# A change to a kernel

A Trainium2 kernel in raw Bass for eight cores. Each change is traced through the code before it is run; then its result is given, and at the end why.

## The inputs

From the reference program:

~~~python
D_MODEL = 1024
BATCH = 8
SEQ = 4096
DEPTH = 1
HEAD_DIM = 64
GRID_W = 64
NA_HEADS = 8
NA_WIN_ROWS = 8
NA_WIN_COLS = 16
NA_QBLOCK_COLS = 16
NA_KBLOCK_COLS = 32
DIL_GROUPS = ((128, 1), (512, 4), (2048, 16))
DIL_HEADS_PER_GROUP = 4
DIL_HEADS = DIL_HEADS_PER_GROUP * len(DIL_GROUPS)
NA_WIDTH = NA_HEADS * HEAD_DIM
DIL_WIDTH = DIL_HEADS * HEAD_DIM
DIL_OUT_WIDTH = DIL_HEADS_PER_GROUP * HEAD_DIM
IN_WIDTHS = (NA_WIDTH, NA_WIDTH, NA_WIDTH, DIL_WIDTH, DIL_WIDTH, DIL_WIDTH, D_MODEL, D_MODEL)
IN_WIDTH = sum(IN_WIDTHS)
D_FF = 4 * D_MODEL
PLE_DIM = 256
ROPE_THETA = 10000.0
RMS_EPS = 1e-6
NEG_INF = -1e30
def setup_inputs(seed: int = 0) -> dict:
    key = jax.random.key(seed)
    ks = jax.random.split(key, 20)
    f32 = jnp.float32
    def nrm(k, shape, fan_in):
        return jax.random.normal(k, shape, f32) * (fan_in ** -0.5)
    def gain(k, shape):
        return 1.0 + 0.01 * jax.random.normal(k, shape, f32)
    return {
        "x": jax.random.normal(ks[0], (BATCH, SEQ, D_MODEL), f32),
        "p": jax.random.normal(ks[1], (DEPTH, BATCH, SEQ, PLE_DIM), f32),
        "positions": (jnp.arange(SEQ, dtype=jnp.int32)[None, :]
                      + jax.random.randint(ks[2], (BATCH, 1), 0, 1024, dtype=jnp.int32)),
        "g_mix": gain(ks[3], (DEPTH, D_MODEL)),
        "w_in": nrm(ks[4], (DEPTH, D_MODEL, IN_WIDTH), D_MODEL),
        "rpb": 0.02 * jax.random.normal(ks[5], (DEPTH, NA_HEADS, 2 * NA_WIN_ROWS - 1, 2 * NA_WIN_COLS - 1), f32),
        "w_branch_na": nrm(ks[6], (DEPTH, NA_WIDTH, D_MODEL), NA_WIDTH),
        "w_branch_dil": nrm(ks[7], (DEPTH, DIL_OUT_WIDTH, D_MODEL), DIL_OUT_WIDTH),
        "w_out": nrm(ks[8], (DEPTH, D_MODEL, D_MODEL), D_MODEL),
        "g_mlp": gain(ks[9], (DEPTH, D_MODEL)),
        "w_up": nrm(ks[10], (DEPTH, D_MODEL, D_FF), D_MODEL),
        "w_down": nrm(ks[11], (DEPTH, D_FF, D_MODEL), D_FF),
        "g_ple": gain(ks[12], (DEPTH, D_MODEL)),
        "w_ple_gate": nrm(ks[13], (DEPTH, D_MODEL, D_MODEL), D_MODEL),
        "w_ple_proj": nrm(ks[14], (DEPTH, PLE_DIM, D_MODEL), PLE_DIM),
        "g_final": gain(ks[15], (D_MODEL,)),
    }
~~~

## The kernel

This version passes the check below. Parts that the changes do not touch are left out, as marked.

~~~python
import numpy as np
import ml_dtypes
from contextlib import ExitStack
import concourse.bass as bass
import concourse.mybir as mybir
from concourse.bass_utils import run_bass_kernel_spmd
F32 = mybir.dt.float32
BF16 = mybir.dt.bfloat16
I32 = mybir.dt.int32
ALU = mybir.AluOpType
AF = mybir.ActivationFunctionType
SEQ = 4096
D = 1024
NT = SEQ // 128
NEG = -30000.0
PI_SAFE = 3.1415925
TWO_PI = 6.283185307179586
# ... lines 18 to 37 stand in the diff
    def up(self, *keys, by=1):
        self.n += by
        for k in keys:
            self.at[k] = (self.handle, self.n)
        return self.handle
class Waiter:
    def __init__(self, e, at):
        self.e, self.at, self.seen = e, at, {}
    def wait_ge(self, *key):
        if key not in self.at:
            return
        sem, n = self.at[key]
        if self.seen.get(sem.num, 0) < n:
            self.e.wait_ge(sem, n)
            self.seen[sem.num] = n
class Ring:
    def __init__(self, name, count, at):
        self.name, self.count, self.at, self.n, self.last = name, count, at, 0, {}
    def take(self, w, *value):
        i = self.n % self.count
        self.n += 1
        if i in self.last:
            w.wait_ge("free", self.name, *self.last[i])
        self.last[i] = value
        self.at["held", self.name, value] = i
        return i
    def held(self, *value):
        return self.at.get(("held", self.name, value), 0)
# ... lines 66 to 68 left out
def _prep_shared(inp):
    f32 = np.float32
    w_in = np.asarray(inp["w_in"][0], f32)
    sh = {}
# ... lines 73 to 79 stand in the diff
            wD[3 * P + k] = w_in[:, np.concatenate(half)].reshape(8, 128, 256).transpose(1, 0, 2)
            wDV[3 * P + k] = w_in[:, 3072 + 64 * h0 + np.arange(128)].reshape(8, 128, 128).transpose(1, 0, 2)
    sh["wD"] = wD.reshape(6, 128, 8 * 256)
    sh["wDV"] = wDV.reshape(6, 128, 8 * 128)
    wN = np.empty((4, 128, 8, 256), f32)
    for pi in range(4):
        cols = np.concatenate([128 * pi + np.arange(128), 512 + 128 * pi + np.arange(128)])
# ... lines 87 to 115 left out
    for i in range(4):
        kc = (8 + 16 * i + np.arange(16)) % 64 if i < 3 else np.concatenate([np.arange(8), np.arange(56, 64)])
        qc = 16 * i + np.arange(32) if i < 3 else np.concatenate([np.arange(16), np.arange(48, 64)])
        cs = np.clip(qc - 8, 0, 48)[None, :]
# ... lines 120 to 133 left out
    half = 32
    invf = (f32(10000.0) ** (-(np.arange(half, dtype=f32)) / f32(half))).astype(f32)
    cst = np.zeros((128, 4), f32)
    cst[:, 0] = invf[np.arange(128) % 32]
    sh["cst"] = cst
    p = np.arange(128)[:, None]
# ... lines 140 to 146 stand in the diff
    first = {"G": 0, "U": 4, "D": 12, "W": 20, "P": 22}
    count = {"G": 4, "U": 8, "D": 8, "W": 2, "P": 2}
    parts = [("G", 0), ("W", 0)]
    for g in range(NG):
        parts += [("G", g + 1), ("U", g), ("D", g), ("W", g + 1), ("P", g)] if g + 1 < NG else [("U", g), ("D", g), ("P", g)]
# ... lines 152 to 172 left out
def dil_pieces(g, n, hs):
    bps = SEQ // DILS[g] // 128
    if bps == 2:
        return 64, 384, [(0, 4 * n + 2 * hs, 256 * hs, 192), (192, 4 * n + 2 * hs + 1, 256 * hs + 64, 192)]
    if hs == 0:
        if 4 * n % bps == 0:
# ... lines 179 to 189 stand in the diff
def spread(ap, d, n):
    if d == 1:
        return ap[:, 512 * n:512 * n + 512]
    if d == 4:
        return ap.rearrange("p (j r) -> p r j", r=4)[:, n // 2, 512 * (n % 2):512 * (n % 2) + 512]
    return ap.rearrange("p (j r) -> p r j", r=16)[:, 2 * n:2 * n + 2, :]
def build_program(at):
    nc = bass.Bass("TRN2", target_bir_lowering=False)
    def din(name, shape, dt):
        return nc.dram_tensor(name, list(shape), dt, kind="ExternalInput").ap()
    x_d = din("x", [SEQ, D], F32)
    p_d = din("p", [256, SEQ], F32)
# ... lines 202 to 208 stand in the diff
    wNV_d = din("wNV", [128, 4096], F32)
    wS_d = din("wS", [N_LOADS, 128, 4096], F32)
    wA_d = din("wA", [128, 4096], F32)
    wB_d = din("wB", [128, 2048], F32)
    wPP_d = din("wPP", [128, 2048], F32)
# ... lines 214 to 221 left out
    cs_d = nc.dram_tensor("cs_keep", [2, 4, 4, 32, 2, 512], F32).ap()
    order = slot_order()
    slot_no = {(p, g, i): l for l, (p, g, i, _) in enumerate(order)}
    with ExitStack() as es:
        def sb(stack, name, shape, dt):
            return stack.enter_context(nc.sbuf_tensor("s_" + name, list(shape), dt))
        def sem(name):
            return Sem(es.enter_context(nc.semaphore(name)), at)
        banks = [es.enter_context(nc.psum_tensor(f"bank{i}", [128, 512], F32)) for i in range(8)]
        cst = sb(es, "cst", [128, 4], F32)
# ... lines 232 to 244 stand in the diff
                bias0 = sb(phn, "bias0", [128, 2, 4, NA_TAB], F32)
                wv = sb(phn, "wv", [128, 8, 512], BF16)
                vst = [sb(phn, f"vst{i}", [128, 4, 4, 192], BF16) for i in range(2)]
                aTb = [sb(phn, f"aTb{i}", [128, 8, 128], BF16) for i in range(6)]
                with ExitStack() as phb:
# ... lines 250 to 261 left out
                vv = [sb(phn, f"vv{i}", [128, 4, 192], BF16) for i in range(6)]
                with ExitStack() as pha:
                    posi = [sb(pha, f"posi{i}", [128, 512], I32) for i in range(2)]
                    kf = sb(pha, "kf", [128, 512], F32)
                    ki = sb(pha, "ki", [128, 512], I32)
                bz = [sb(phn, f"bz{i}", [128, 2, 480], F32) for i in range(2)]
                osb = [[sb(phn, f"osb{hi}_{i}", [128, 512], F32) for i in range(2)] for hi in range(2)]
# ... lines 269 to 274 stand in the diff
                for i in range(2):
                    qd.append(sb(phd, f"qd{i}", [128, SEQ], BF16))
                    kd.append(sb(phd, f"kd{i}", [128, SEQ], BF16))
                vd = [sb(phd, f"vd{i}", [128, 4, 192], BF16) for i in range(6)]
                wdv = [sb(phd, f"wdv{i}", [128, 8, 128], BF16) for i in range(2)]
                acc = [sb(phd, f"acc{i}", [128, SEQ], F32) for i in range(2)]
# ... lines 281 to 303 left out
        const_in = sem("const_in")
        gmix_in = sem("gmix_in")
        dmask_in = sem("dmask_in")
        pos_in = [sem(f"pos_in{i}") for i in range(2)]
        x_in = [sem(f"x_in{i}") for i in range(8)]
        wqk_in = [sem(f"wqk_in{i}") for i in range(2)]
        wv_in = sem("wv_in")
        bias0_in = sem("bias0_in")
        bias_in = [sem(f"bias_in{i}") for i in range(2)]
        v_out = [sem(f"v_out{i}") for i in range(2)]
        vv_in = [sem(f"vv_in{i}") for i in range(6)]
        yst_out = [sem(f"yst_out{i}") for i in range(2)]
# ... lines 316 to 322 stand in the diff
        slot_in = [sem(f"slot_in{i}") for i in range(NSLOT)]
        conv_in = [sem(f"conv_in{i}") for i in range(2)]
        aT_out = sem("aT_out")
        aTg_in = sem("aTg_in")
        yg_in = sem("yg_in")
        pT_in = [sem(f"pT_in{i}") for i in range(2)]
        cT_in = [sem(f"cT_in{i}") for i in range(3)]
        h_in = [sem(f"h_in{i}") for i in range(2)]
        grow_in = sem("grow_in")
        out_done = sem("out_done")
        pe_done = sem("pe_done")
        act_done = sem("act_done")
        dve_done = sem("dve_done")
        pool_done = sem("pool_done")
        sc = Ring("sc", 3, at)
        ob = Ring("ob", 3, at)
        pj = Ring("pj", 2, at)
        anr = Ring("an", 2, at)
        kr = Ring("k", 6, at)
        qr = Ring("q", 5, at)
# ... lines 343 to 352 stand in the diff
        SC, OB, PJ = 0, 3, 6
        def t_ring(t):
            return (OB, ob) if t < 20 else (PJ, pj)
        def v_ring(n):
            return (SC, sc) if n < 3 else (PJ, pj)
        ps = Ring("ps", 8, at)
# ... lines 359 to 364 stand in the diff
            e = nc.sync
            w = Waiter(e, at)
            def load_norm_x(t):
                if t < NT:
                    i = x_buf(t)
                    w.wait_ge("free", "x", x_last(t))
                    e.dma_start(out=xall[i][:], in_=x_d[t * 128:(t + 1) * 128, :]).then_inc(x_in[i].up(("x", t), by=16), 16)
            def keep_aT(f):
                for j in range(4):
                    w.wait_ge("aT", 4 * f + j)
                e.dma_start(out=aT_d[f], in_=aT[:, :, f * 512:(f + 1) * 512]).then_inc(aT_out.up(("aT_kept", f), by=16), 16)
            def load_pos(half):
                e.dma_start(out=posi[half][:], in_=pos_d[half]).then_inc(pos_in[half].up(("pos", half), by=16), 16)
            def keep_cs(half, tab):
                w.wait_ge("cso", half, tab)
                e.dma_start(out=cs_d[half].rearrange("r q f a j -> (q f) r a j")[:, :, tab, :],
                            in_=(rc, ang)[tab][half][:, :].unsqueeze(1).broadcast_to([128, 4, 512])).then_inc(
# ... lines 382 to 398 left out
            def load_v(c):
# ... lines 400 to 402 left out
                e.dma_start(out=vv[i][:, :, :], in_=v_d[p, n].rearrange("p (i f) -> p i f", i=4)).then_inc(vv_in[i].up(("vv", c), by=16), 16)
            def keep_y(*value):
                if value[0] == "na":
                    ft, n = divmod(value[1], 8)
                else:
                    _, P, _, n = unit(value[1])
                    ft = 4 + P
                i = ysr.held(*value)
                w.wait_ge("y", *value, 0)
                w.wait_ge("y", *value, 1)
                e.dma_start(out=y_d[n][:, ft, :], in_=yst[i][:]).then_inc(yst_out[i].up(("free", "yst") + value, by=16), 16)
# ... lines 414 to 442 stand in the diff
            for t in range(1, 8):
                load_norm_x(t)
                if t == 2:
                    e.dma_start(out=cst[:], in_=cst_d[:, :]).then_inc(const_in.up(("const",), by=16), 16)
                    load_pos(0)
            load_pos(1)
            for m in range(N_NA + NLAG + 1):
# ... lines 450 to 466 left out
                if m == 28:
                    w.wait_ge("cs_kept")
                    e.dma_start(out=dmask[:], in_=dmask_d[:, :]).then_inc(dmask_in.up(("dmask",), by=16), 16)
# ... lines 470 to 475 left out
                if m >= NLAG + 2:
                    keep_y("na", m - NLAG - 2)
                if m in (N_NA - 2, N_NA - 1):
                    load_cs(m - N_NA + 2)
# ... lines 480 to 487 stand in the diff
                    w.wait_ge("conv", 0 if order[l][3] < 8 else 1)
                    e.dma_start(out=slots[l % NSLOT][:], in_=wSb_d[order[l][3]]).then_inc(
                        slot_in[l % NSLOT].up(("slot", l), by=16), 16)
            def load_a(g):
                w.wait_ge("gates_end", g - 1)
                w.wait_ge("aT_kept", NG - 1)
                e.dma_start(out=aTg[:], in_=aT_d[g]).then_inc(aTg_in.up(("aTg", g), by=16), 16)
            def load_y(g):
                w.wait_ge("gates_end", g - 1)
                e.dma_start(out=yg[:], in_=y_d[g]).then_inc(yg_in.up(("yg", g), by=16), 16)
            def load_x(g):
                w.wait_ge("out", g - 2)
                e.dma_start(out=hh[g % 2][:], in_=x_d[g * 512:(g + 1) * 512, :].rearrange("(t p) n -> p t n", p=128)).then_inc(
                    h_in[g % 2].up(("x_h", g), by=16), 16)
            def store_out(g):
                for tt in range(4):
                    w.wait_ge("final", g, tt)
                    t = 4 * g + tt
# ... lines 506 to 514 stand in the diff
                    for part in range(2):
                        for half in range(2):
                            w.wait_ge("qkd", N_DIL // 8 - 1, part, half)
                    for l in range(4):
                        load_slot(l)
                if dc == N_DIL + DLAG - 2:
                    w.wait_ge("dprojV", N_DIL - 1)
                    w.wait_ge("g0_end")
                    load_a(0)
                    for k in range(40, 42):
                        w.wait_ge("free", "yst", "dil", k)
# ... lines 526 to 532 left out
            for dc in range(N_DIL - 2, N_DIL):
                w.wait_ge("free", "yst", "dil", dc)
            e.dma_start(out=grow[:], in_=grows_d[1:4, :].partition_broadcast(128)).then_inc(grow_in.up(("grow",), by=16), 16)
# ... lines 536 to 548 left out
        def pool_program():
# ... lines 550 to 565 left out
            def scale_y(value, src):
# ... lines 567 to 570 left out
                for hi in range(2):
                    rows = slice(64 * hi, 64 * hi + 64)
                    keys = [("y", *value, hi), ("free", f"os{hi}", *value)]
# ... lines 574 to 580 left out
            def convert(l):
                k = 0 if l < 8 else 1
                e.dma_start(out=wSb_d[l], in_=wS_d[l]).then_inc(conv_in[k].up(("conv", k), by=16), 16)
            def load_wdl(u):
                if u < 6:
                    if u < 2:
                        w.wait_ge("biased", 32 * 2 + 31, 0)
                        w.wait_ge("biased", 32 * 2 + 31, 1)
# ... lines 589 to 592 left out
            def load_wdv(u):
                if u < 6:
                    if u >= 2:
                        w.wait_ge("dprojV", 8 * u - 9)
                    e.dma_start(out=wdv[u % 2][:], in_=wDV_d[u].rearrange("p (k n) -> p k n", k=8)).then_inc(
                        wdv_in[u % 2].up(("wdv", u), by=16), 16)
# ... lines 599 to 605 stand in the diff
                    w.wait_ge("t", dc, 0)
                    w.wait_ge("t", dc, 1)
                    keys = [("rot", dc, half)]
# ... lines 609 to 611 left out
                    o = AB[:, half, :]
                    if d == 1:
                        o = o[:, 512 * n:512 * n + 512]
                    else:
# ... lines 616 to 621 stand in the diff
                    for j in range(4):
                        w.wait_ge("aT", 4 * n + j)
                src = aT[:, :, n * 512:(n + 1) * 512].rearrange("p k (r c) -> p k r c", r=8)
                dst = aTb[k][:, :, :].rearrange("p k (r c) -> p k r c", r=8)
                if i < 3:
                    e.tensor_copy(out=dst, in_=src[:, :, :, 8 + 16 * i:24 + 16 * i]).then_inc(pool_done.up(("aTb", n, i)), 1)
                else:
                    e.tensor_copy(out=dst[:, :, :, 0:8], in_=src[:, :, :, 0:8]).then_inc(pool_done.up(), 1)
                    e.tensor_copy(out=dst[:, :, :, 8:16], in_=src[:, :, :, 56:64]).then_inc(pool_done.up(("aTb", n, i)), 1)
            for t in range(6):
                norm_rstd(t)
                if t == 0:
                    e.dma_start(out=wqk[0][:], in_=wN_d[0].rearrange("p (k n) -> p k n", k=8)).then_inc(wqk_in[0].up(("wqk", 0), by=16), 16)
                if t == 2:
                    e.dma_start(out=wv[:], in_=wNV_d.rearrange("p (k n) -> p k n", k=8)).then_inc(wv_in.up(("wv",), by=16), 16)
            for m in range(N_NA + NLAG + 1):
# ... lines 638 to 649 left out
                if m == 5:
                    e.dma_start(out=wqk[1][:], in_=wN_d[1].rearrange("p (k n) -> p k n", k=8)).then_inc(wqk_in[1].up(("wqk", 1), by=16), 16)
# ... lines 652 to 660 left out
                    load_wdl(0)
                    load_wdl(1)
                if m >= N_NA:
# ... lines 664 to 676 stand in the diff
                        load_wdv(dc // 8)
                if dc == NLAG + 1:
                    convert(13)
                if 8 <= dc < N_DIL and dc % 8 in (2, 4):
                    convert(14 + 2 * (dc // 8 - 1) + (2, 4).index(dc % 8))
                if dc == N_DIL + 2:
                    for part in range(2):
                        for half in range(2):
                            w.wait_ge("qkd", N_DIL // 8 - 1, part, half)
                    e.dma_start(out=wA[:], in_=wA_d.rearrange("p (k n) -> p k n", k=4)).then_inc(wpost_in[0].up(("wA",), by=16), 16)
                    e.dma_start(out=wB[:], in_=wB_d.rearrange("p (k n) -> p k n", k=2)).then_inc(wpost_in[1].up(("wB",), by=16), 16)
                if dc == N_DIL + DLAG:
                    w.wait_ge("dprojV", N_DIL - 1)
                    w.wait_ge("g0_end")
                    w.wait_ge("aT_kept", NG - 1)
                    e.dma_start(out=wPP[:], in_=wPP_d.rearrange("p (k n) -> p k n", k=2)).then_inc(wpost_in[2].up(("wPP",), by=16), 16)
# ... lines 693 to 714 left out
                    e.tensor_tensor(out=mxT[:, c, :], in0=mm_[mmr.held("na", g, c)][:], in1=mm_[mmr.held("dl", g, c)][:], op=ALU.add).then_inc(
                        pool_done.up(("mxT", g, c), ("free", "mm", "na", g, c), ("free", "mm", "dl", g, c)), 1)
# ... lines 717 to 740 left out
        def pe_program():
# ... lines 742 to 744 left out
            def transpose_norm(t):
# ... lines 746 to 748 left out
                src = an[anr.held(t)]
# ... lines 750 to 774 left out
            def na_scores(s_):
# ... lines 776 to 778 left out
                first, width, pieces = na_pieces(n)
# ... lines 780 to 782 left out
                for (c0, kb, r0, nr) in pieces:
                    for hi in range(2):
# ... lines 785 to 788 left out
                        if (c0, kb) == pieces[-1][0:2]:
                            keys = [("na_score", s_, hi)]
# ... lines 791 to 797 left out
            def na_pv(s_):
                c, i = divmod(s_, 4)
                p, n = divmod(c, 8)
                first, width, pieces = na_pieces(n)
                pt = PT[ptr.held("na", s_)]
# ... lines 803 to 808 left out
                for hi in range(2):
# ... lines 810 to 814 left out
                    keys = []
# ... lines 816 to 827 left out
            def dproj(half, dc):
                u, P, g, n = unit(dc)
# ... lines 830 to 835 left out
            def dproj_v(dc):
                u, P, g, n = unit(dc)
# ... lines 838 to 848 left out
            def dil_scores(x):
                dc, hs = divmod(x, 2)
                u, P, g, n = unit(dc)
                first, width, pieces = dil_pieces(g, n, hs)
                bk = [banks[SC + sc.take(w, "dil", x, hi)] for hi in range(2)]
                for half in range(2):
                    w.wait_ge("qkd", u, 0, half)
                    if g == 0 and n >= 3:
                        w.wait_ge("qkd", u, 1, half)
                for (c0, kb, q0, nq) in pieces:
                    for hi in range(2):
# ... lines 860 to 862 left out
                        if (c0, kb) == pieces[-1][0:2]:
                            keys = [("dil_score", x, hi)]
                            if hs and hi and n == 7:
                                keys.append(("att_end", u))
                            m.then_inc(pe_done.up(*keys), 1)
            def dil_pv(x):
# ... lines 869 to 875 stand in the diff
                w.wait_ge("masked", x)
                for kb in sorted({kb // 4 for _, kb, _, _ in pieces}):
                    w.wait_ge("vd", 8 * u + kb)
                for hi in range(2):
                    bk = banks[OB + ob.held("dil", dc, hi)]
                    for k, (c0, kb, q0, nq) in enumerate(pieces):
                        m = e.matmul(bk[:, q0:q0 + nq], lhsT=vd[vdr.held(8 * u + kb // 4)][:, kb % 4, 64 * hi:64 * hi + 128],
                                     rhs=pt[:, hi, c0:c0 + nq], start=(hs == 0 and k == 0), stop=(hs == 1 and k == len(pieces) - 1),
                                     skip_group_check=True)
                    keys = []
# ... lines 886 to 892 stand in the diff
                            keys.append(("free", "vd", dc))
                    if keys:
                        m.then_inc(pe_done.up(*keys), 1)
# ... lines 896 to 977 left out
            def up(g):
                for fc in range(32):
                    wu, l = slot("U", g, fc // 4, "p (o k j) -> p o k j", o=4, k=8)
                    bk = banks[ps.take(w, "up", g, fc)]
                    for tt in range(4):
                        w.wait_ge("cT", "c", g, tt)
                    for kc in range(8):
                        m = e.matmul(bk[:, :], lhsT=wu[:, fc % 4, kc, :], rhs=(cT if g < NG - 1 else mxT)[:, kc, :], start=(kc == 0), stop=(kc == 7))
                    m.then_inc(pe_done.up(("up", g, fc), ("slot_read", l), ("up_end", g)), 1)
# ... lines 987 to 1038 left out
        def act_program():
# ... lines 1040 to 1053 left out
            def q_out(c):
                i = qr.take(w, c)
                w.wait_ge("projq", c)
                e.copy(out=qT[i][:], in_=banks[PJ + pj.held("q", c)][:, :]).then_inc(act_done.up(("q", c), ("free", "pj", "q", c)), 1)
# ... lines 1058 to 1065 left out
            def na_exp(s_):
                c, i = divmod(s_, 4)
                first, width, pieces = na_pieces(c % 8)
                j = ptr.take(w, "na", s_)
                w.wait_ge("biased", s_, 0)
                w.wait_ge("biased", s_, 1)
                e.activation(out=PT[j][:, :, 0:width], in_=bz[bzr.held(s_)][:, :, 0:width], func=AF.Exp).then_inc(
                    act_done.up(("na_exp", s_), ("free", "bz", s_)), 1)
            def na_out(c):
                i = osr[1].take(w, "na", c)
                w.wait_ge("na_out", c, 1)
                e.copy(out=osb[1][i][:], in_=banks[OB + ob.held("na", c, 1)][:, :]).then_inc(
                    act_done.up(("osb", c, 1), ("free", "ob", "na", c, 1)), 1)
            def reciprocal(value, src, ready):
                i = rcr.take(w, *value)
                w.wait_ge("cs_kept")
                for hi in (1, 0):
                    w.wait_ge(*ready, hi)
                    e.activation(out=recip[i][64 * hi:64 * hi + 64, :], in_=src[hi][64 - 64 * hi:128 - 64 * hi, :], func=AF.Ln).then_inc(
# ... lines 1085 to 1091 stand in the diff
                    for tab in range(2):
                        e.activation(out=(rc, ang)[tab][half][:], in_=(rc, ang)[tab][half][:], func=AF.Sin).then_inc(
                            act_done.up(("cso", half, tab)), 1)
            def dv_out(dc):
                i = vdr.take(w, dc)
                w.wait_ge("dprojV", dc)
                if dc < 6:
                    w.wait_ge("vd_ones", dc)
                e.copy(out=vd[i][:, :, :].rearrange("p b (g j) -> p b g j", g=3)[:, :, 0:3:2, :],
                       in_=banks[PJ + pj.held("dV", dc)][:, :].rearrange("p (b h j) -> p b h j", b=4, h=2)).then_inc(
                    act_done.up(("vd", dc), ("free", "pj", "dV", dc)), 1)
            def dil_exp(x):
# ... lines 1104 to 1110 stand in the diff
                        act_done.up(("dil_exp", x, hi), ("free", "sc", "dil", x, hi)), 1)
            def first_acc(dc):
                u, P, g, n = unit(dc)
# ... lines 1114 to 1124 stand in the diff
                if t >= 2 and t % 2 == 1:
                    norm_out(t - 2)
            for m in range(N_NA + NLAG + 1):
                for i in range(4):
# ... lines 1129 to 1140 left out
                        q_out(m)
                    if 8 <= m < N_NA and i == 3:
                        q_out(m)
# ... lines 1144 to 1150 stand in the diff
                    if 0 <= x < 2 * N_DIL:
                        dil_exp(x)
# ... lines 1153 to 1159 stand in the diff
                        reciprocal(("dil", a - 1), [acc[hi][:, 512 * n:512 * n + 512] for hi in range(2)], ("acc", a - 1))
            ended(3, "act", act_done)
            def first_gates():
# ... lines 1163 to 1188 left out
            def turn(kind, g, tt):
                i = cnr.held(kind, g, tt)
                w.wait_ge("cn", kind, g, tt)
                dst = cT
                if kind == "c" and g == NG - 1:
                    dst = mxT
# ... lines 1195 to 1245 left out
        def dve_program():
# ... lines 1247 to 1262 left out
            def k_out(c):
                i = kr.take(w, c)
                w.wait_ge("projk", c)
                src = banks[PJ + pj.held("k", c)][:, :]
                e.tensor_copy(out=kT[i][:, 0:3, :].rearrange("p i (r j) -> p i r j", r=8),
                              in_=src.rearrange("p (r c) -> p r c", r=8)[:, :, 8:56].rearrange("p r (i j) -> p i r j", i=3)).then_inc(dve_done.up(), 1)
                e.tensor_copy(out=kT[i][:, 3, :].rearrange("p (r s j) -> p r s j", r=8, s=2),
                              in_=src.rearrange("p (r g s) -> p r g s", r=8, g=8)[:, :, 0:8:7, :]).then_inc(
# ... lines 1271 to 1279 left out
            def na_bias(s_):
                c, i = divmod(s_, 4)
                p, n = divmod(c, 8)
                first, width, pieces = na_pieces(n)
                j = bzr.take(w, s_)
                w.wait_ge("bias", p)
                for hi in range(2):
                    w.wait_ge("na_score", s_, hi)
                    e.scalar_tensor_tensor(out=bz[j][:, hi, 0:width], in0=banks[SC + sc.held("na", s_, hi)][:, 0:width], scalar=0.125,
                                           in1=bias[p % 2][:, hi, i, first:first + width], op0=ALU.mult, op1=ALU.add).then_inc(
                        dve_done.up(("biased", s_, hi), ("free", "sc", "na", s_, hi)), 1)
            def na_out(c):
                i = osr[0].take(w, "na", c)
                w.wait_ge("na_out", c, 0)
                e.tensor_copy(out=osb[0][i][:], in_=banks[OB + ob.held("na", c, 0)][:, :]).then_inc(
                    dve_done.up(("osb", c, 0), ("free", "ob", "na", c, 0)), 1)
            def angles(half, step):
                a, r = ang[half], rc[half]
                if step == 0:
                    w.wait_ge("pos", half)
                    e.tensor_copy(out=a[:], in_=posi[half][:]).then_inc(dve_done.up(("ang0", half), ("pos_read", half)), 1)
                if step == 1:
                    w.wait_ge("ang0", half)
                    w.wait_ge("const")
                    e.tensor_scalar(out=a[:], in0=a[:], scalar1=cst[:, 0:1], scalar2=None, op0=ALU.mult).then_inc(dve_done.up(("ang1", half)), 1)
                if step == 2:
                    w.wait_ge("ang1", half)
                    e.tensor_scalar(out=ki[:], in0=a[:], scalar1=float(1.0 / TWO_PI), scalar2=None, op0=ALU.mult).then_inc(dve_done.up(("ki", half)), 1)
                if step == 3:
                    w.wait_ge("ki", half)
                    e.tensor_copy(out=kf[:], in_=ki[:]).then_inc(dve_done.up(("kf", half)), 1)
                if step == 4:
                    w.wait_ge("kf", half)
                    e.scalar_tensor_tensor(out=a[:], in0=kf[:], scalar=-CW1, in1=a[:], op0=ALU.mult, op1=ALU.add).then_inc(dve_done.up(("ang2", half)), 1)
                if step == 5:
                    w.wait_ge("ang2", half)
                    e.scalar_tensor_tensor(out=a[:], in0=kf[:], scalar=-CW2, in1=a[:], op0=ALU.mult, op1=ALU.add).then_inc(dve_done.up(("ang3", half)), 1)
                if step == 6:
                    w.wait_ge("ang3", half)
                    e.tensor_scalar(out=r[:], in0=a[:], scalar1=float(np.pi / 2), scalar2=None, op0=ALU.add).then_inc(dve_done.up(("rc0", half)), 1)
                if step == 7:
                    w.wait_ge("rc0", half)
                    e.tensor_scalar(out=kf[:], in0=r[:], scalar1=float(np.pi), scalar2=-TWO_PI, op0=ALU.is_gt, op1=ALU.mult).then_inc(dve_done.up(("kf2", half)), 1)
                if step == 8:
                    w.wait_ge("kf2", half)
                    e.tensor_tensor(out=r[:], in0=r[:], in1=kf[:], op=ALU.add).then_inc(dve_done.up(("rc1", half)), 1)
                if step == 9:
                    w.wait_ge("rc1", half)
                    e.tensor_scalar(out=r[:], in0=r[:], scalar1=PI_SAFE, scalar2=-PI_SAFE, op0=ALU.min, op1=ALU.max).then_inc(dve_done.up(("rcs", half)), 1)
# ... lines 1329 to 1349 stand in the diff
                e.tensor_tensor(out=pt, in0=pt, in1=dmask[:, first:first + width].unsqueeze(1).broadcast_to([128, 2, width]),
                                op=ALU.min).then_inc(dve_done.up(("masked", x)), 1)
            def add_acc(dc):
                u, P, g, n = unit(dc)
                for hi in range(2):
# ... lines 1355 to 1361 stand in the diff
                    w.wait_ge("rot", N_DIL - 1, half)
                    for p_ in range(2):
                        w.wait_ge("qkd", N_DIL // 8 - 1, p_, half)
                w.wait_ge("att_end", N_DIL // 8 - 2)
# ... lines 1366 to 1374 left out
            for m in range(N_NA + NLAG + 1):
                for i in range(4):
# ... lines 1377 to 1393 left out
                    if m >= N_NA and i < 2:
                        rotary(m - N_NA, i)
# ... lines 1396 to 1409 stand in the diff
                w.wait_ge("end", 3, en)
            def rstd_col(k, g, tt):
                return stat[:, k * NT + 4 * g + tt:k * NT + 4 * g + tt + 1]
            def normed(kind, k, g, tt):
# ... lines 1414 to 1417 left out
                e.scalar_tensor_tensor(out=cn[i][:], in0=hh[g % 2][:, tt, :], scalar=st, in1=grow[:, k, :], op0=ALU.mult, op1=ALU.mult).then_inc(
                    dve_done.up(("cn", kind, g, tt)), 1)
            def final(g, tt):
# ... lines 1421 to 1423 left out
                e.scalar_tensor_tensor(out=hs, in0=hs, scalar=st, in1=grow[:, 2, :], op0=ALU.mult, op1=ALU.mult).then_inc(
# ... lines 1425 to 1518 left out
        at = {}
# ... lines 1520 to 1531 left out
~~~

## The check

Each version is built for the chip and then run in the instruction-level simulator with its race detector on. The run must end, and the outputs must be finite and agree with the reference within bounds. A version can fail by a data race, a semaphore race, a deadlock, NaN or inf, wrong values, a read of memory that it has not written, or a refusal by the build. The simulator fills memory that was never written with NaN and refuses most reads of bytes that still belong to an earlier tile.

## Change 1, to the kernel above

~~~diff
--- before.py
+++ after.py
@@ -18,20 +18,21 @@
 CW1 = 6.28125
 CW2 = TWO_PI - CW1
 DILS = (1, 4, 16)
-DIL_ORDER = (2, 1, 0)
+DIL_ORDER = ((2, 1, 0), (1, 2, 0))
 NA_TAB = 736
 N_NA = 32
 N_DIL = 48
 LAG = 3
 NLAG = 4
 DLAG = 11
-VLAG = 9
+VLAG = 8
 N_LOADS = 24
 NSLOT = 7
 NG = 8
 ENGINES = ("pe", "act", "dve", "pool", "sp")
 FILL = {51: (1,), 52: (0, 1), 53: (0, 1), 54: (0, 1), 55: (0, 1), 56: (0,)}
 N_EARLY = 5
+BOTH = (5, 6, 7)
 class Sem:
     def __init__(self, handle, at):
         self.handle, self.n, self.at = handle, 0, at
@@ -73,7 +74,7 @@
     wD = np.empty((6, 128, 8, 256), f32)
     wDV = np.empty((6, 128, 8, 128), f32)
     for P in range(2):
-        for k, g in enumerate(DIL_ORDER):
+        for k, g in enumerate(DIL_ORDER[P]):
             h0 = 4 * g + 2 * P
             lo, hi = np.arange(32), 32 + np.arange(32)
             half = [np.concatenate([base + 64 * h + part for base in (1536, 2304) for h in (h0, h0 + 1)]) for part in (lo, hi)]
@@ -140,7 +141,7 @@
     f = np.arange(256)[None, :]
     big = np.float32(3.3895313892515355e38)
     m = np.where((p <= f) & (f <= p + 128), big, f32(0.0))
-    dm = np.concatenate([m[:, 192:256], m[:, 64:256], m, m, m[:, 0:192], m[:, 0:64]], axis=1)
+    dm = np.concatenate([m[:, 192:256], m[:, 64:256], m, m[:, 0:192], m[:, 0:64]], axis=1)
     sh["dmask"] = np.ascontiguousarray(dm.astype(ml_dtypes.bfloat16))
     return sh
 def slot_order():
@@ -179,11 +180,15 @@
             return 64, 448, [(0, 4 * n, 0, 192), (192, 4 * n + 1, 64, 256)]
         return 0, 512, [(0, 4 * n - 1, 0, 64), (64, 4 * n, 0, 192), (256, 4 * n + 1, 64, 256)]
     if (4 * n + 4) % bps == 0:
-        return 512, 448, [(0, 4 * n + 2, 192, 256), (256, 4 * n + 3, 320, 192)]
-    return 512, 512, [(0, 4 * n + 2, 192, 256), (256, 4 * n + 3, 320, 192), (448, 4 * n + 4, 448, 64)]
+        return 256, 448, [(0, 4 * n + 2, 192, 256), (256, 4 * n + 3, 320, 192)]
+    return 256, 512, [(0, 4 * n + 2, 192, 256), (256, 4 * n + 3, 320, 192), (448, 4 * n + 4, 448, 64)]
 def unit(dc):
     u = dc // 8
-    return u, u // 3, DIL_ORDER[u % 3], dc % 8
+    return u, u // 3, DIL_ORDER[u // 3][u % 3], dc % 8
+def cs_buf(dc):
+    return dc % 2 if dc < 6 else (dc - 6) % 3
+def cs_last(dc):
+    return dc - 2 if dc < 8 else dc - 3
 def early_gates(dc, hs):
     order = [(c, hs_) for c in sorted(FILL) for hs_ in FILL[c]]
     return [divmod(order.index((dc, hs)), 2)] if (dc, hs) in order else []
@@ -202,7 +207,7 @@
     pos_d = din("pos", [2, 128, 512], I32)
     cst_d = din("cst", [128, 4], F32)
     identb_d = din("ident_bf", [128, 128], BF16)
-    dmask_d = din("dmask", [128, 1024], BF16)
+    dmask_d = din("dmask", [128, 768], BF16)
     wD_d = din("wD", [6, 128, 2048], F32)
     wDV_d = din("wDV", [6, 128, 1024], F32)
     wN_d = din("wN", [4, 128, 2048], F32)
@@ -232,13 +237,16 @@
         mhalf = sb(es, "mhalf", [128, 1], F32)
         with ExitStack() as mix:
             aT = sb(mix, "aT", [128, 8, SEQ], BF16)
-            PT = [sb(mix, f"PT{i}", [128, 2, 512], BF16) for i in range(4)]
+            with ExitStack() as phs:
+                sin2 = sb(phs, "sin2", [128, 512], F32)
+            PT = [sb(mix, f"PT{i}", [128, 2, 512], BF16) for i in (3, 0, 1, 2)]
+            PT = PT[1:] + PT[:1]
             with ExitStack() as pht:
                 ang = [sb(pht, f"ang{i}", [128, 512], F32) for i in range(2)]
                 rc = [sb(pht, f"rc{i}", [128, 512], F32) for i in range(2)]
             recip = [sb(mix, f"recip{i}", [128, 512], F32) for i in range(2)]
             yst = [sb(mix, f"yst{i}", [128, 512], BF16) for i in range(2)]
-            dmask = sb(mix, "dmask", [128, 1024], BF16)
+            dmask = sb(mix, "dmask", [128, 768], BF16)
             with ExitStack() as phn:
                 with ExitStack() as phx:
                     xe = [sb(phx, f"xe{i}", [128, D], F32) for i in range(4)]
@@ -269,6 +277,8 @@
             with ExitStack() as phd:
                 wdl = [sb(phd, f"wdl{i}", [128, 8, 256], BF16) for i in range(2)]
                 cs = [sb(phd, f"cs{i}", [128, 2, 512], F32) for i in range(2)]
+                cos2 = sb(phd, "cos2", [128, 512], F32)
+                tables = [(cs[0][:, 0, :], cs[0][:, 1, :]), (cs[1][:, 0, :], cs[1][:, 1, :]), (cos2[:, :], sin2[:, :])]
                 tt_ = [sb(phd, f"t{i}", [128, 2, 512], F32) for i in range(4)]
                 AB = sb(phd, "AB", [128, 2, SEQ], BF16)
                 qd, kd = [], []
@@ -316,7 +326,7 @@
         cso_out = sem("cso_out")
         wdl_in = [sem(f"wdl_in{i}") for i in range(2)]
         wdv_in = [sem(f"wdv_in{i}") for i in range(2)]
-        cs_in = [sem(f"cs_in{i}") for i in range(2)]
+        cs_in = [sem(f"cs_in{i}") for i in range(3)]
         qkd_in = [sem(f"qkd_in{i}") for i in range(8)]
         ident_in = sem("ident_in")
         wpost_in = [sem(f"wpost_in{i}") for i in range(3)]
@@ -343,10 +353,10 @@
         vr = Ring("v", 6, at)
         bzr = Ring("bz", 2, at)
         ptr = Ring("PT", 4, at)
+        ptd = Ring("PTd", 3, at)
         osr = [Ring(f"os{i}", 2, at) for i in range(2)]
         rcr = Ring("recip", 2, at)
         ysr = Ring("yst", 2, at)
-        csr = Ring("cs", 2, at)
         tr_ = Ring("t", 4, at)
         vdr = Ring("vd", 6, at)
         abk = Ring("aTb", 6, at)
@@ -359,6 +369,8 @@
         cnr = Ring("cn", 3, at)
         sgr = Ring("sg", 4, at)
         mmr = Ring("mm", 4, at)
+        def by_residue(bank, g):
+            return bank[:, :].rearrange("p (r j) -> p r j", r=2) if DILS[g] == 16 else bank[:, :]
         def ended(stage, name, s):
             at["end", stage, name] = (s.handle, s.n)
         def sp_program():
@@ -414,29 +426,19 @@
             def load_cs(dc):
                 if dc < N_DIL:
                     _, _, g, n = unit(dc)
-                    i = csr.take(w, dc)
+                    i = cs_buf(dc)
                     w.wait_ge("biased", 32 * 2 + 31, 1)
                     w.wait_ge("cs_kept")
-                    e.dma_start(out=cs[i][:, :, :], in_=cs_d[n % 2, :, n // 2]).then_inc(cs_in[i].up(("cs", dc), by=16), 16)
-            def arrange(u, part, cols, dc):
-                w.wait_ge("na_end")
-                w.wait_ge("biased", 4 * N_NA - 1, 1)
-                w.wait_ge("recip", "na", N_NA - 1)
-                w.wait_ge("att_end", u - 2)
-                for half in range(2):
-                    w.wait_ge("rot", dc, half)
-                    w.wait_ge("arranged", u - 1, half)
-                    for hi in range(2):
-                        for k, dst in enumerate((qd[u % 2], kd[u % 2])):
-                            e.dma_start(out=dst[64 * hi + 32 * half:64 * hi + 32 * half + 32, cols],
-                                        in_=AB[64 * k + 32 * hi:64 * k + 32 * hi + 32, half, cols]).then_inc(
-                                qkd_in[4 * (u % 2) + 2 * part + half].up(("qkd", u, part, half), ("arranged", u, half), by=16), 16)
-            def arrange_after(dc):
-                u, P, g, n = unit(dc)
-                if g == 0 and n in (3, 7):
-                    arrange(u, n // 4, slice(2048 * (n // 4), 2048 * (n // 4) + 2048), dc)
-                elif n == 7:
-                    arrange(u, 0, slice(0, SEQ), dc)
+                    if dc == 8:
+                        w.wait_ge("na_end")
+                    else:
+                        w.wait_ge("free", "cs", cs_last(dc))
+                    if i < 2:
+                        e.dma_start(out=cs[i][:, :, :], in_=cs_d[n % 2, :, n // 2]).then_inc(cs_in[i].up(("cs", dc), by=16), 16)
+                    else:
+                        for a in range(2):
+                            e.dma_start(out=tables[2][a], in_=cs_d[n % 2, :, n // 2, :, a, :]).then_inc(
+                                cs_in[i].up(("cs", dc), by=16), 16)
             load_norm_x(0)
             e.dma_start(out=gmix[:], in_=gmix_d[:, :]).then_inc(gmix_in.up(("gmix",), by=16), 16)
             e.dma_start(out=identb[:], in_=identb_d[:, :]).then_inc(ident_in.up(("ident",), by=16), 16)
@@ -480,8 +482,6 @@
                 if m >= N_NA:
                     load_cs(m - N_NA + 2)
             keep_y("na", N_NA - 1)
-            for dc in range(NLAG + 1):
-                arrange_after(dc)
             def load_slot(l):
                 if l < len(order):
                     w.wait_ge("slot_read", l - NSLOT)
@@ -506,9 +506,9 @@
                     e.dma_start(out=out_d[t * 128:(t + 1) * 128, :], in_=hh[g % 2][:, tt, :]).then_inc(
                         out_done.up(("out", g), by=16), 16)
             for dc in range(NLAG + 1, N_DIL + DLAG + 2):
-                load_cs(dc + 2)
-                if dc < N_DIL:
-                    arrange_after(dc)
+                if dc == NLAG + 1:
+                    load_cs(dc + 2)
+                load_cs(dc + 3)
                 if dc >= DLAG + 2 and unit(dc - DLAG - 2)[2] == 0:
                     keep_y("dil", dc - DLAG - 2)
                 if dc == N_DIL + 1:
@@ -599,7 +599,7 @@
             def rotate(dc):
                 u, P, g, n = unit(dc)
                 d = DILS[g]
-                for half in range(2):
+                for half in range(1 if dc in BOTH else 2):
                     if n == 0:
                         w.wait_ge("qkd", u - 1, 0, half)
                         w.wait_ge("qkd", u - 1, 1, half)
@@ -616,6 +616,25 @@
                         o = o.rearrange("p (r j) -> p r j", r=d)[:, :, 512 // d * n:512 // d * (n + 1)]
                         a, b = a.rearrange("p (j r) -> p r j", r=d), b.rearrange("p (j r) -> p r j", r=d)
                     e.tensor_tensor(out=o, in0=a, in1=b, op=ALU.add if half else ALU.subtract).then_inc(pool_done.up(*keys), 1)
+            def arrange(u, part, cols, dc):
+                w.wait_ge("na_end")
+                w.wait_ge("biased", 4 * N_NA - 1, 1)
+                w.wait_ge("recip", "na", N_NA - 1)
+                w.wait_ge("att_end", u - 2)
+                for half in range(2):
+                    w.wait_ge("rot", dc, half)
+                    w.wait_ge("arranged", u - 1, half)
+                    for hi in range(2):
+                        for k, dst in enumerate((qd[u % 2], kd[u % 2])):
+                            e.dma_start(out=dst[64 * hi + 32 * half:64 * hi + 32 * half + 32, cols],
+                                        in_=AB[64 * k + 32 * hi:64 * k + 32 * hi + 32, half, cols]).then_inc(
+                                qkd_in[4 * (u % 2) + 2 * part + half].up(("qkd", u, part, half), ("arranged", u, half), by=16), 16)
+            def arrange_after(dc):
+                u, P, g, n = unit(dc)
+                if g == 0 and n in (3, 7):
+                    arrange(u, n // 4, slice(2048 * (n // 4), 2048 * (n // 4) + 2048), dc)
+                elif n == 7:
+                    arrange(u, 0, slice(0, SEQ), dc)
             def block_tokens(n, i):
                 k = abk.take(w, n, i)
                 if i == 0:
@@ -664,13 +683,13 @@
                     rotate(m - N_NA)
             w.wait_ge("biased", 4 * N_NA - 1, 1)
             w.wait_ge("na_end")
-            for i in range(6):
-                e.memset(vd[i][:], 1.0).then_inc(pool_done.up(("vd_ones", i)), 1)
+            w.wait_ge("recip", "na", N_NA - 1)
             load_wdv(0)
             load_wdv(1)
             for dc in range(NLAG + 1, N_DIL + DLAG + 2):
                 if dc < N_DIL:
                     rotate(dc)
+                    arrange_after(dc)
                     if dc % 8 == 1 and dc > 8:
                         load_wdl(dc // 8 + 1)
                     if dc % 8 == 1 and dc > 16:
@@ -869,7 +888,7 @@
                 dc, hs = divmod(x, 2)
                 u, P, g, n = unit(dc)
                 first, width, pieces = dil_pieces(g, n, hs)
-                pt = PT[ptr.held("dil", x)]
+                pt = PT[ptd.held("dil", x)]
                 if hs == 0:
                     for hi in range(2):
                         ob.take(w, "dil", dc, hi)
@@ -886,7 +905,7 @@
                     if hs:
                         keys.append(("dil_out", dc, hi))
                     if hi:
-                        keys.append(("free", "PT", "dil", x))
+                        keys.append(("free", "PTd", "dil", x))
                         if hs and n > 0:
                             keys.append(("free", "vd", dc - 1))
                         if hs and n == 7:
@@ -1085,7 +1104,7 @@
                         act_done.up(("lnsum", *value, hi)), 1)
                 w.wait_ge("lnsum", *value, 0)
                 e.activation(out=recip[i][:], in_=recip[i][:], func=AF.Exp, scale=-1.0).then_inc(act_done.up(("recip",) + value), 1)
-            def tables():
+            def sines():
                 for half in range(2):
                     w.wait_ge("angs", half)
                     w.wait_ge("rcs", half)
@@ -1104,7 +1123,8 @@
                 dc, hs = divmod(x, 2)
                 u, P, g, n = unit(dc)
                 first, width, pieces = dil_pieces(g, n, hs)
-                j = ptr.take(w, "dil", x)
+                w.wait_ge("na_end")
+                j = ptd.take(w, "dil", x)
                 for hi in range(2):
                     w.wait_ge("dil_score", x, hi)
                     e.activation(out=PT[j][:, hi, 0:width], in_=banks[SC + sc.held("dil", x, hi)][:, 0:width], func=AF.Exp, scale=0.125).then_inc(
@@ -1114,11 +1134,10 @@
                 for hi in range(2):
                     w.wait_ge("dil_out", dc, hi)
                     if P == 1:
-                        w.wait_ge("y", "dil", 23, hi)
+                        w.wait_ge("y", "dil", 23 if n % 2 else 19, hi)
                     elif n == 0:
                         w.wait_ge("na_end")
-                    src = banks[OB + ob.held("dil", dc, hi)][:, :]
-                    e.copy(out=spread(acc[hi][:, :], DILS[g], n), in_=src.rearrange("p (r j) -> p r j", r=2)).then_inc(
+                    e.copy(out=spread(acc[hi][:, :], DILS[g], n), in_=by_residue(banks[OB + ob.held("dil", dc, hi)], g)).then_inc(
                         act_done.up(("acc", dc, hi), ("free", "ob", "dil", dc, hi)), 1)
             for t in range(6):
                 norm_square(t)
@@ -1144,7 +1163,7 @@
                     if i == 3 and m >= NLAG + 1:
                         reciprocal(("na", m - NLAG - 1), [osb[hi][osr[hi].held("na", m - NLAG - 1)] for hi in range(2)], ("osb", m - NLAG - 1))
                 if m == 3:
-                    tables()
+                    sines()
             for dc in range(NLAG + 1, N_DIL + DLAG + 2):
                 for hs in range(2):
                     x = 2 * (dc - DLAG) + hs
@@ -1153,7 +1172,7 @@
                     if hs == 1 and 0 <= dc - VLAG < N_DIL:
                         dv_out(dc - VLAG)
                     a = dc - DLAG - 1
-                    if hs == 1 and 0 <= a < N_DIL and unit(a)[2] == 2:
+                    if hs == 1 and 0 <= a < N_DIL and unit(a)[0] % 3 == 0:
                         first_acc(a)
                     if hs == 0 and 0 <= a - 1 < N_DIL and unit(a - 1)[2] == 0:
                         n = unit(a - 1)[3]
@@ -1329,21 +1348,39 @@
                 if step == 10:
                     e.tensor_scalar(out=a[:], in0=a[:], scalar1=PI_SAFE, scalar2=-PI_SAFE, op0=ALU.min, op1=ALU.max).then_inc(dve_done.up(("angs", half)), 1)
             def rotary(dc, half):
+                if dc - 2 in BOTH:
+                    w.wait_ge("rot", dc - 2, 0)
                 i = tr_.take(w, dc, half)
-                j = csr.held(dc)
+                cos, sin = tables[cs_buf(dc)]
                 src = banks[PJ + pj.held("AB", dc, half)]
                 w.wait_ge("dproj", dc, half)
                 w.wait_ge("cs", dc)
-                e.tensor_tensor(out=tt_[i][:, 0, :], in0=src[:, :], in1=cs[j][:, 0, :], op=ALU.mult).then_inc(dve_done.up(), 1)
+                e.tensor_tensor(out=tt_[i][:, 0, :], in0=src[:, :], in1=cos, op=ALU.mult).then_inc(dve_done.up(), 1)
                 keys = [("t", dc, half), ("free", "pj", "AB", dc, half)]
                 if half:
                     keys.append(("free", "cs", dc))
-                e.tensor_tensor(out=tt_[i][:, 1, :], in0=src[:, :], in1=cs[j][:, 1, :], op=ALU.mult).then_inc(dve_done.up(*keys), 1)
+                e.tensor_tensor(out=tt_[i][:, 1, :], in0=src[:, :], in1=sin, op=ALU.mult).then_inc(dve_done.up(*keys), 1)
+            def add_half(dc):
+                n = unit(dc)[3]
+                w.wait_ge("na_end")
+                w.wait_ge("t", dc, 1)
+                o = AB[:, 1, :].rearrange("p (r j) -> p r j", r=16)[:, :, 32 * n:32 * n + 32]
+                a = tt_[tr_.held(dc, 1)][:, 0, :].rearrange("p (j r) -> p r j", r=16)
+                b = tt_[tr_.held(dc, 0)][:, 1, :].rearrange("p (j r) -> p r j", r=16)
+                e.tensor_tensor(out=o, in0=a, in1=b, op=ALU.add).then_inc(
+                    dve_done.up(("rot", dc, 1), ("free", "t", dc, 0), ("free", "t", dc, 1)), 1)
+            def ones():
+                w.wait_ge("na_end")
+                w.wait_ge("na_exp", 4 * N_NA - 1)
+                w.wait_ge("y", "na", N_NA - 1, 1)
+                w.wait_ge("recip", "na", N_NA - 1)
+                for i in range(6):
+                    e.memset(vd[i][:, :, 64:128], 1.0).then_inc(dve_done.up(("vd_ones", i)), 1)
             def dil_mask(x):
                 dc, hs = divmod(x, 2)
                 u, P, g, n = unit(dc)
                 first, width, pieces = dil_pieces(g, n, hs)
-                pt = PT[ptr.held("dil", x)][:, :, 0:width]
+                pt = PT[ptd.held("dil", x)][:, :, 0:width]
                 w.wait_ge("dmask")
                 w.wait_ge("dil_exp", x, 0)
                 w.wait_ge("dil_exp", x, 1)
@@ -1355,7 +1392,7 @@
                     w.wait_ge("dil_out", dc, hi)
                     w.wait_ge("acc", 8 * u - 1, hi)
                     a = spread(acc[hi][:, :], DILS[g], n)
-                    e.tensor_tensor(out=a, in0=banks[OB + ob.held("dil", dc, hi)][:, :], in1=a, op=ALU.add).then_inc(
+                    e.tensor_tensor(out=a, in0=by_residue(banks[OB + ob.held("dil", dc, hi)], g), in1=a, op=ALU.add).then_inc(
                         dve_done.up(("acc", dc, hi), ("free", "ob", "dil", dc, hi)), 1)
             def keep_gate(c, part):
                 for half in range(2):
@@ -1396,14 +1433,18 @@
             for dc in range(NLAG + 1, N_DIL + DLAG + 1):
                 for hs in range(2):
                     x = 2 * (dc - DLAG) + hs
+                    if dc < N_DIL:
+                        rotary(dc, hs)
+                    if hs and dc in BOTH:
+                        add_half(dc)
+                    if dc == NLAG + 2 and hs:
+                        ones()
                     if 0 <= x < 2 * N_DIL:
                         dil_mask(x)
-                    if dc < N_DIL:
-                        rotary(dc, hs)
                     for c, part in early_gates(dc, hs):
                         keep_gate(c, part)
                     a = dc - DLAG - 1
-                    if hs == 1 and 0 <= a < N_DIL and unit(a)[2] != 2:
+                    if hs == 1 and 0 <= a < N_DIL and unit(a)[0] % 3:
                         add_acc(a)
             ended(3, "dve", dve_done)
             for en in ("pe", "act", "pool", "dve"):
~~~

### Trace

1. Hunks in order.
- Constants: `DIL_ORDER` becomes one tuple per P; `VLAG` 9 to 8; `BOTH = (5, 6, 7)`.
- `wD`/`wDV` and `unit` take the new order.
- `dm` loses one `m`; `dil_pieces` hs=1 starts at 256; `dmask` shrinks from 1024 to 768 columns.
- `cs_buf`/`cs_last` replace `csr`; a third table is `cos2` (in `phd`) and `sin2` (under PT3); `cs_in` becomes 3 semaphores.
- `ptd`, a ring of 3, replaces `ptr` for dilated work.
- `arrange` moves from the SP queue to Pool; its loop calls move too.
- `vd` ones move from Pool to DVE, columns 64:128 only.
- `rotate` skips half 1 for `BOTH`; `add_half` on DVE does it.
- `first_acc`/`add_acc` select by `u % 3`; `by_residue`; new `y` waits.
- `rotary` goes ahead of `dil_mask`.

2. Does the shorter mask match? The new blocks are 64, 192, 256, 192, 64 columns, with edges 0, 64, 256, 512, 704, 768. For hs=0, `64, 448` covers 192+256 and `0, 512` covers 64+192+256. For hs=1, 256..704 is `m` then `m[:,0:192]`, and 512 columns reach `m[:,0:64]`. For `bps == 2`, 64..448 is `m[:,64:256]` then the first 192 columns of `m`. All agree.

3. Order of units: u = 0..5 gives g = 2, 1, 0, 1, 2, 0, and `wD[3 * P + k]` matches. For u=3 (d=4), `spread` gives [128,512] and `by_residue` gives `bank[:, :]`. For u=4 (d=16) both are [128,2,256]. Does the early write at u=3 hit accumulators still being read? With d=4 an even n writes tokens 0..2047, read by y of dc 16..19; an odd n writes 2048..4095, read by dc 20..23. The line `23 if n % 2 else 19` fits. `reciprocal` for dc 23 is on ACT at step 36, hs 0, ahead of `first_acc(24)` at hs 1.

4. Tables: SP calls `load_cs(0..6)` in the m loop, then 7 and 8 at dc=5, then 9 at dc=6, up to 47 at dc=44. Buffers: 4→0, 5→1, 6→0, 7→1, 8→2, 9→0, 11→2. `cs_last(6)`=4, `cs_last(7)`=5, `cs_last(9)`=6, `cs_last(11)`=8; each names the same buffer. Buffer 2 takes two DMAs on one semaphore, and the recorded value is after both (32), so a wait needs both in full. The DMA page of the Trainium skill allows only that full sum to mean landed data. The third load waits for `("free","cs",8)`, so its increments cannot mix.

5. `sin2` and PT3: both are 2048 bytes after `aT`; `PT[1:] + PT[:1]` restores indices 0..3. Dilated work uses only PT0..2. `load_cs(8)` waits for `na_end`, as does `dil_exp`. The line that sets `na_end` is left out.

6. `add_half`: pieces `tt_(dc,1)[0]` plus `tt_(dc,0)[1]` into `AB[:,1]`, views [128,16,32]. It frees both `t` entries although Pool may still read them for half 0. `rotary(7..9)` first waits for `("rot", dc - 2, 0)`, which closes the reuse. `arrange(0)` waits for `rot` 7 of both halves, and dc 5 and 6 have lower counts on the same semaphores.

7. Queue order: can Pool's `arrange` block? u=2 at dc=19 waits for `att_end` 0, raised by the scores of dc 7 at step 18; u=5 at dc=43 waits for step 42. No cycle shows. `dv_out(0)` on ACT at step 8 needs `ones`, on DVE at dc=7, which waits only for work of the first phase. The vd ring: `dv_out(dc)` needs the PV of dc-5, whose exponent ACT issued at step dc+6, before dc+8. PE's own order is left out.

8. Moved addresses in `phd`, counted from its base: wdl 0..8192, cs to 16384, `cos2` to 18432, `tt_` to 34816, `AB` to 51200. Below them lie, in `phn`, bias0 (2·4·736·4 = 23552), wv to 31744, vst to 44032, aTb to 56320. `tt_` reaches 3072 bytes into vst0 instead of 1024. `rotary` waits for `cs`, which SP issued after most of its vector loads, and for `dproj`, behind the V projection on PE. The waits inside `load_v` are left out.

9. The base itself: `ang` and `rc` live in `pht`, which closes before `recip`, so those bytes are reused. `pht` is 4·2048 = 8192 bytes. Before, `recip` 4096 + `yst` 2048 + `dmask` 2048 = 8192, so the overlay ended exactly at `phn`. Now `dmask` is 1536 and the sum is 7680. The last 512 bytes of `rc[1]` (columns 384..511) therefore lie on the first 512 bytes of `phn`: `xe0`, then `bias0[:, 0, 0, 0:128]`, later `wdl[0]`.

10. Are these users apart in time? `rc[1]` is written by `angles(1, 6..9)` on DVE, rewritten by `sines()` on ACT at the end of m=3, and read by `keep_cs(1, 0)` on SP. Its release is `cs_kept`. `reciprocal` (recip), the dmask load at m=28 and `load_cs` wait for it.

`bias0` is the table of p=0 and must have landed before `na_bias(0)`. `reciprocal(("na", m - NLAG - 1))` at m=5 is for c=0, which puts c=0's scores near m=4, just behind `sines`. `bias0` is then read for all of c=0..7. So the bias DMA into these bytes and the table's writes and reads fall into the same stretch, on SP or Pool and DVE/ACT.

No changed line adds a `cs_kept` wait to the bias load, and before this change it had no need for one. Its text is left out, so an incidental wait cannot be excluded. `xe0` is a second partner: `load_norm_x(4)` fills it first and a norm step reads it, while `angles` prints waits only on `pos`, `const` and its own chain.

11. Space: `phd` grows by 2048 and the base drops by 512. Listed `phd` is 130048 bytes (wdl 8192, cs 8192, cos2 2048, tt 16384, AB 16384, qd/kd 32768, vd 9216, wdv 4096, acc 32768). With aT 65536, PT 8192 and 7680 that is 211456, against about 208 KiB usable by the SBUF page of the Trainium skill. The small tensors `cst` and `mhalf` come on top.

12. Operands: `ones` is a DVE memset into SBUF; `dv_out` fills columns 0:64 and 128:192, so no vd byte stays unwritten. `sines` frees the name `tables`.

13. Weighing: rings, masks, order and accumulators close. The 512-byte overlap of `rc[1]` with `bias0` follows from printed sizes, and no printed line orders the two. The race detector should meet it early, before any wrong table reaches an output. Doubt remains because the bias load is unseen. Forecast: a data race.

Verdict before the run: it fails with a data race (chance of passing: 20 in 100).

### Result

The version failed with a data race.

~~~text
RaceCondition: Single-core race (core 0)
WRITE(s_rc1) without proper synchronization with prior op WRITE(s_bias0) that updates bias0_in to 16, but this WRITE only waited on bias0_in >= 0. The prior op is SDMA packets on SWDGE queue 0 (qPoolDynamic) engines 0,1,2,3,4,5,6,7,8,9,10,11,12,13,14,15 (#2 on engine 0).
Prior Instruction I-1055 :  PL DMACopy out=[dt.float32@s_bias0_set:[[5888, 128], [1, 2944]]] in=[dt.float32@rpbx_set:[[2944, 128], [1, 2944]]] queue=qPoolDynamic mode=Copy oob_is_err=True cce_op=AluOpType.bypass single_packet=False ant_dge_precooked=False  update:S[bias0_in]+=16
Current Instruction I-20725 : DVE TensorScalarPtr out=[dt.float32@s_rc1_set:[[512, 128], [1, 512]]] in=[dt.float32@s_ang1_set:[[512, 128], [1, 512]], 1.5707963267948966] op0=AluOpType.add reverse0=False op1=AluOpType.bypass reverse1=False apply_transpose=False is_tensor_scalar_addr=False is_scalar_tensor_tensor=False is_tensor_tensor_scan=False negate_second_output=False  update:S[dve_done]++1
~~~

## Trying a fix

Steps 9 and 10 found this: I-20725 is `angles(1, 6)` writing `rc1`, I-1055 the Pool load of `bias0`, unordered through `bias0_in`. A repair can separate their bytes; 512 bytes opening `phn` restore its former base and leave `phd` unmoved.

~~~diff
--- before.py
+++ after.py
@@ -249,4 +249,5 @@
             dmask = sb(mix, "dmask", [128, 768], BF16)
             with ExitStack() as phn:
+                sb(phn, "rc_tail", [128, 256], BF16)
                 with ExitStack() as phx:
                     xe = [sb(phx, f"xe{i}", [128, D], F32) for i in range(4)]
~~~

The pad takes the last 512 bytes of `rc[1]`, so `xe0` and `bias0` start at 8192 again. `phn` needs no more space than before the change; `phd` keeps its total. `wdl[0]` still meets that tail, but its load waits for `biased` 95, behind `na_exp` on ACT, after the `cs_kept` wait in `reciprocal`. The main risk is another race hidden by the first, where `phd` tensors moved against left-out `phn` tensors. Chance of passing: 66 in 100.

The patched version passed the check.

The run confirms that the pad removes the reported race with no further failure; the patched version was not run on a chip. It cures the fault by placement: no wait is added, the smaller `dmask` stays, and 512 bytes of `phn` lie unused. The feared race between `phd` and `phn` tensors did not appear. `wdl[0]` still shares the tail of `rc[1]`, ordered by the waits the forecast names.

## Why change 1 failed

The deciding rule, that two writes to the same bytes need an order, is the checker's, shown by its message; the overlap comes from the code. In the earlier kernel the tensors laid over `pht` summed to exactly 8192 bytes, so `phn` began where `rc[1]` ended. A chip could be harmed too: two live tables hold the same bytes, so bias or cosines can be lost.

The trace in hindsight. Step 9 decided it, with 7680 against 8192, and step 10 named the `bias0` load as partner. At least two details are false. Step 7: "`ones`, on DVE at dc=7"; the line is `dc == NLAG + 2`, so dc=6. Step 10: "`rc[1]` is written by `angles(1, 6..9)`"; steps 6, 8 and 9 write `r`, and step 7 writes `kf`.

Step 10 left the bias load's waits open; the result shows that none orders it with this write. Its second partner, `xe0`, rested on left-out norm lines and was not reported; the pad in the patched version moves `xe0` off these bytes as well. Steps 5, 7 and 8 also leaned on left-out lines.

To carry over. When a buffer in a hand-overlaid SBUF layout shrinks, re-add the scopes laid over the same base: a closed scope that used to end at or before the start of the next buffers may now reach into them, and the existing waits may not order that pair.
